# A change to a kernel

A Trainium2 kernel in raw Bass. Each change is traced through the code before it is run; then its result is given, and at the end why.

## The inputs

From the reference program:

~~~python
D_MODEL = 1024
BATCH = 1
SEQ = 512
DEPTH = 2
GRID_W = 64
Q_BLOCK = 128
N_BRANCHES = 4
BRANCH_WIDTH = 256
A_Q_HEADS = 4
A_KV_HEADS = 2
A_HEAD_DIM = 64
ROPE_THETA = 10000.0
SSM_HEADS = 4
SSM_HEAD_DIM = 64
SSM_GROUPS = 2
SSM_STATE = 128
SSM_CONV = 5
SSM_CHUNK = 128
DIFF_HEADS = 4
DIFF_QK_DIM = 32
DIFF_V_DIM = 64
REL_BUCKETS = 32
REL_MAX_DIST = 128
SGU_GROUPS = 4
SGU_GROUP_DIM = 64
SGU_CHUNK = 128
N_EXPERTS = 16
EC_CAPACITY = 2
D_FF_EXPERT = 1024
PLE_DIM = 256
EPS = 1e-6
IN_SIZES = (
    A_Q_HEADS * A_HEAD_DIM, A_KV_HEADS * A_HEAD_DIM, A_KV_HEADS * A_HEAD_DIM,
    SSM_HEADS * SSM_HEAD_DIM, SSM_HEADS * SSM_HEAD_DIM,
    SSM_GROUPS * SSM_STATE, SSM_GROUPS * SSM_STATE, SSM_HEADS, SSM_HEADS,
    DIFF_HEADS * 2 * DIFF_QK_DIM, DIFF_HEADS * 2 * DIFF_QK_DIM, DIFF_HEADS * DIFF_V_DIM,
    2 * SGU_GROUPS * SGU_GROUP_DIM,
)
IN_WIDTH = sum(IN_SIZES)
CONV_CH = SSM_HEADS * SSM_HEAD_DIM + 2 * SSM_GROUPS * SSM_STATE
HEAD_DIM = 64
BLOCK = 128
def setup_inputs(seed=0):
    out = dict(first_inputs(seed))
    for name, value in second_inputs(seed + 1).items():
        if name != "x":
            out[name + "_2"] = value
    return out
def setup_inputs(seed=0):
    import zlib
    import numpy as np
    out = dict(_drawn_inputs(seed))
    spreads = {}
    factors = {'g_qnorm': 8.0,
     'g_knorm': 8.0,
     'd_skip': 3.976,
     'g_sgu': 2.807,
     'b_spatial': 2.767,
     'g_ple': 4.825,
     'norm_g_2': 8.0,
     'b_ada_2': 6.608,
     'sinks_2': 64.0,
     'w_br_a_2': 2.898,
     'w_br_b_2': 2.775}
    for name, (base, spread) in spreads.items():
        noise = np.random.default_rng([zlib.crc32(name.encode()), seed]).standard_normal(out[name].shape)
        drawn = base * np.exp(spread * noise) if base else spread * noise
        out[name] = __import__('jax').numpy.asarray(drawn.astype(out[name].dtype))
    for name, factor in factors.items():
        out[name] = (out[name] * factor).astype(out[name].dtype)
    return out
~~~

## The kernel

This version passes the check below. Parts that the changes do not touch are left out, as marked.

~~~python
from contextlib import ExitStack
import itertools
import math
import numpy as np
import concourse.bass as bass
from concourse import mybir
F32 = mybir.dt.float32
F32R = mybir.dt.float32r
ACT = mybir.ActivationFunctionType
ALU = mybir.AluOpType
AX_X = mybir.AxisListType.X
P = 128
S = 512
# ... lines 14 to 29 left out
SIGNALS = [
# ... lines 31 to 38 left out
    "stage_a", "stage_b", "stage_c", "stage_d", "stage_e", "stage_f", "stage_g", "stage_h", "pool_ready",
    "slab_landed_0", "slab_landed_1", "slab_landed_2", "slab_hi", "slab_lo", "dense_ready", "dense_scalar", "dense_vector", "rotated",
    "relu_used", "side_landed_0", "side_landed_1", "gate_done", "merged_sum", "merged_hi", "x_loaded", "sink_done",
    "stick_logits", "stick_log", "stick_ln", "stick_sums", "stick_subtracted", "stick_copied", "stick_probs", "stick_output", "stick_taken",
# ... lines 43 to 46 left out
        self.bank = 0
# ... lines 48 to 54 left out
class Tally:
    def __init__(self):
        self.counts, self.name, self.value = {}, None, 0
    def add(self, name):
        self.name = name
        self.value = self.counts[name] = self.counts.get(name, 0) + 1
        return 1
def mixer_kernel(nc, a, out):
    with ExitStack() as ctx:
# ... lines 64 to 91 left out
        T = sb("work", [P, 6144])
# ... lines 93 to 99 left out
        PS = ctx.enter_context(nc.psum_tensor("ps", [P, 8, 512], F32))
# ... lines 101 to 121 left out
        def load_constants():
# ... lines 123 to 125 left out
            with nc.Block() as block:
# ... lines 127 to 142 left out
                def _(e):
                    for c in range(2):
                        e.wait_ge(s["stage_c"], c + 1)
                        e.activation(rows[:, c, :], PS[0:4, c, :], ACT.Copy).then_inc(s["stage_b"], 1)
                    e.wait_ge(s["landed_0"], 32)
                    e.activation(ident_once[:, :], ident, ACT.Copy).then_inc(s["hi_ready"], 1)
                    e.activation(neg_lt_once[:, :], neg_lt, ACT.Copy).then_inc(s["hi_ready"], 1)
# ... lines 150 to 159 left out
        def turn_to_float32(e, s, n, scale_col=None, bias_col=None):
            for j in range(n):
# ... lines 162 to 165 left out
                if scale_col is None:
                    ins = e.activation(dst, src, ACT.Copy)
                elif bias_col is None:
                    ins = e.activation(dst, src, ACT.Copy, scale=scale_col[:, j:j + 1])
# ... lines 170 to 172 left out
        def scaled_hi(e, s, n, scale_col):
            for j in range(n):
                e.wait_ge(s["turned"], j + 1)
                e.activation(T_hi[:, j, :], PS[:, j % 4, :], ACT.Copy, scale=scale_col[:, j:j + 1]).then_inc(s["turned_taken_scalar"], 1)
# ... lines 177 to 194 left out
        def norm_stage(loads, scale_col, bias_col=None, experts_of=None, save=False, slabs=None, ple=None):
# ... lines 196 to 198 left out
            with nc.Block() as block:
# ... lines 200 to 219 left out
                def _(e):
                    st = Tally()
                    e.activation(root, ident[:, 0:4], ACT.Sqrt).then_inc(s["scalar_step"], st.add("scalar_step"))
                    for t in range(2):
                        e.wait_ge(s[st.name], st.value)
                        e.activation(junk, X[:, t, :], ACT.Square, accum_out=ssq[:, t:t + 1]).then_inc(s["scalar_step"], st.add("scalar_step"))
                    e.wait_ge(s[st.name], st.value)
                    e.activation(junk[:, 0:1], ssq[:, 0:1], ACT.Copy).then_inc(s["squares_ready"], 1)
# ... lines 228 to 230 left out
                    for t in range(2, NT):
                        e.activation(U[:, t, :], X[:, t, :], ACT.Copy, scale=rstd[:, t:t + 1]).then_inc(s["scaled_by_scalar"], 1)
                    if loads:
                        e.wait_ge(s["inputs_loaded"], 16 * len(loads))
                    if ple is not None:
                        e.wait_ge(slot_loaded[0], EXPERT_LOADS + 16)
                        e.activation(W_hi[:, 0, :], landing[:, 0, :], ACT.Copy).then_inc(s["slab_hi"], 1)
# ... lines 238 to 241 left out
                    if slabs is not None:
                        e.wait_ge(s["slab_landed_0"], 16)
                        e.activation(ring_hi[:, 0, :], ring_land[:, 0, :], ACT.Copy).then_inc(s["slab_hi"], 1)
                @block.vector
                def _(e):
                    st = Tally()
                    for t in range(2, NT):
                        if t > 2:
                            e.wait_ge(s[st.name], st.value)
                        e.tensor_tensor_reduce(squares, X[:, t, :], X[:, t, :], 1.0, 0.0, ALU.mult, ALU.add, ssq[:, t:t + 1]).then_inc(s["vector_step"], st.add("vector_step"))
                    e.wait_ge(s[st.name], st.value)
# ... lines 253 to 279 left out
        def split_hi(e, s, kh, width):
            n = 4 * width
            e.activation(W_hi[:, kh, 0:n], landing[:, kh, 0:n], ACT.Copy).then_inc(s["hi_ready"], 1)
# ... lines 283 to 287 left out
        def rope_tile(e, s, st, step, x, heads, parts, table, t, tmp_a, tmp_b):
# ... lines 289 to 297 left out
            e.wait_ge(s[st.name], st.value)
# ... lines 299 to 305 left out
        def front_stage(l):
# ... lines 307 to 365 left out
            with nc.Block() as block:
# ... lines 367 to 546 left out
                def _(e):
                    st = Tally()
                    def to_hi(q):
# ... lines 550 to 553 left out
                        e.activation(ring_hi[:, q % 3, :], ring_land[:, q % 3, :], ACT.Copy).then_inc(s["slab_hi"], 1)
                    def evict(o):
                        e.wait_ge(s["dense_ready"], step_of_tile(o) + 1)
                        src = PS[:, o % 4, :]
                        t = (o - 6) % 4
                        if o < 6:
                            e.activation(x_pad[:, o, 2:514], src, ACT.Copy).then_inc(s["dense_scalar"], 1)
                        elif o < 10:
                            e.activation(Z[:, t, Z_Z:Z_Z + 256], src[:, 0:256], ACT.Copy, scale=0.5)
                            e.activation(Z[:, t, C_V:C_V + 256], src[:, 256:512], ACT.Copy).then_inc(s["dense_scalar"], 1)
                        elif o < 14:
                            e.activation(Z[:, t, A_QK:A_QK + 512], src, ACT.Copy).then_inc(s["dense_scalar"], 1)
                        elif o < 18:
                            e.activation(Z[:, t, D_UV:D_UV + 512], src, ACT.Copy).then_inc(s["dense_scalar"], 1)
                        else:
                            e.activation(Z[:, o - 18, C_Q:C_Q + 512], src, ACT.Copy).then_inc(s["dense_scalar"], 1)
# ... lines 570 to 579 left out
                    def take_tokens(t):
                        e.wait_ge(s["turned"], t + 1)
                        e.activation(tok[:, t, :], PS[:, 4 + t, :], ACT.Copy).then_inc(s["turned_taken_scalar"], 1)
# ... lines 583 to 587 left out
                    e.activation(dt_hi[:, :, :], dt_land.rearrange("p (k n) -> p k n", k=KD), ACT.Copy).then_inc(s["hi_ready"], 1)
# ... lines 589 to 593 left out
                    e.activation(dt_T, PS[0:8, 7, :], ACT.Copy).then_inc(dt_taken, 1)
                    e.wait_ge(s["inputs_loaded"], 80)
                    e.activation(ea, alog, ACT.Exp).then_inc(s["scalar_step"], st.add("scalar_step"))
                    evict(0)
                    e.wait_ge(s["stage_a"], 1)
                    e.activation(sp, dtx, ACT.Abs).then_inc(s["scalar_step"], st.add("scalar_step"))
                    e.wait_ge(s[st.name], st.value)
                    e.activation(sp, sp, ACT.Exp, scale=-1.0).then_inc(s["scalar_step"], st.add("scalar_step"))
                    e.wait_ge(s[st.name], st.value)
                    e.activation(sp, sp, ACT.Ln, bias=1.0).then_inc(s["stage_b"], 1)
                    evict(1)
                    evict(2)
# ... lines 606 to 608 left out
                    evict(3)
                    for i in range(4):
                        decay_exp(i)
                    evict(4)
# ... lines 613 to 615 left out
                    evict(5)
# ... lines 617 to 625 left out
                    evict(6)
                    for t in range(NT):
                        take_tokens(t)
                    evict(7)
                    evict(8)
                    to_hi(6)
                    evict(9)
# ... lines 633 to 635 left out
                    evict(10)
                    evict(11)
                    to_hi(8)
                    evict(12)
                    square(0)
                    evict(13)
# ... lines 642 to 648 left out
                    for o in range(14, 18):
                        evict(o)
                    e.wait_ge(s["merged_sum"], 3)
                    for o in range(18, 21):
                        evict(o)
                    e.wait_ge(s["merged_sum"], 4)
                    evict(21)
# ... lines 656 to 672 left out
                def _(e):
# ... lines 674 to 687 left out
                    def take_rows(i):
                        d, t = pairs[i]
                        rows = PS[:, 4 + (i + 1) % 4, :].rearrange("p (h n) -> p h n", h=4)
                        last = 0 if d else P - 1
                        e.wait_ge(s["stage_g"], i + 1)
                        inner(e.tensor_copy(r_last[:, d, t, :], rows[:, :, last]))
# ... lines 694 to 774 left out
                    e.tensor_tensor(dtx, PS[:, 6, 0:32].rearrange("p (t c) -> p t c", t=NT), dtb.unsqueeze(1).to_broadcast([P, NT, 8]), ALU.add).then_inc(s["stage_a"], 1)
# ... lines 776 to 846 left out
        def embedding_stage(l):
# ... lines 848 to 850 left out
            with nc.Block() as block:
# ... lines 852 to 895 left out
                def _(e):
# ... lines 897 to 900 left out
                    def add(q):
                        for t in range(NT):
                            d = X[:, t, q * 512:(q + 1) * 512]
                            e.wait_ge(s["exp_done"], NT * q + t + 1)
                            if q:
                                e.wait_ge(s["side_ready"], t + 1)
                            e.tensor_tensor(tmp[:, t, :], sg[:, t, :], PS[:, 4 + t, :], ALU.mult).then_inc(s["gate_used"], st.add("gate_used"))
                            e.wait_ge(s[st.name], st.value)
                            e.tensor_tensor(d, d, tmp[:, t, :], ALU.add).then_inc(s["vector_step"], st.add("vector_step"))
# ... lines 910 to 914 left out
                    e.wait_ge(s[st.name], st.value)
# ... lines 916 to 935 left out
        def route_stage(l):
# ... lines 937 to 944 left out
            with nc.Block() as block:
# ... lines 946 to 952 left out
                def _(e):
# ... lines 954 to 961 left out
                    ins.then_inc(s["stage_a"], 1)
# ... lines 963 to 971 left out
                def _(e):
                    e.wait_ge(s["product_ready"], 1)
                    e.activation(scores_T, PS[0:N_EXP, 3, :], ACT.Copy).then_inc(s["product_taken"], 1)
# ... lines 975 to 977 left out
                    e.activation(aff_T, PS[0:N_EXP, 1, :], ACT.Copy).then_inc(s["stage_e"], 1)
# ... lines 979 to 982 left out
                def _(e):
# ... lines 984 to 987 left out
                    e.wait_ge(s["stage_a"], 1)
                    scores = PS[:, 0, 0:NT * N_EXP].rearrange("p (t n) -> p t n", t=NT)
                    e.tensor_reduce(mx, scores, AX_X, ALU.max).then_inc(s["vector_step"], st.add("vector_step"))
                    e.wait_ge(s[st.name], st.value)
# ... lines 992 to 994 left out
                    e.wait_ge(s[st.name], st.value)
                    e.reciprocal(inv, sm).then_inc(s["vector_step"], st.add("vector_step"))
                    e.wait_ge(s[st.name], st.value)
# ... lines 998 to 1000 left out
                    for _r in range(CAP // 8):
                        e.wait_ge(s[st.name], st.value)
                        e.max(top, left).then_inc(s["vector_step"], st.add("vector_step"))
                        e.wait_ge(s[st.name], st.value)
                        e.match_replace(left, top, left, -1.0).then_inc(s["vector_step"], st.add("vector_step"))
                    e.wait_ge(s[st.name], st.value)
                    e.tensor_scalar(mask, left, 0.0, None, ALU.is_lt).then_inc(s["vector_step"], st.add("vector_step"))
                    e.wait_ge(s[st.name], st.value)
                    e.wait_ge(s["pool_ready"], 1)
                    e.tensor_tensor_scan(rank, ones_row, mask, 0.0, ALU.mult, ALU.add).then_inc(s["vector_step"], st.add("vector_step"))
                    e.wait_ge(s[st.name], st.value)
                    e.tensor_tensor(rank, rank, mask, ALU.mult).then_inc(s["vector_step"], st.add("vector_step"))
                    e.wait_ge(s[st.name], st.value)
# ... lines 1014 to 1016 left out
                    e.wait_ge(s[st.name], st.value)
                    choose(e, 0).then_inc(s["vector_step"], st.add("vector_step"))
                    e.wait_ge(s[st.name], st.value)
        def expert_stage(l, gain_col):
# ... lines 1021 to 1026 left out
            with nc.Block() as block:
# ... lines 1028 to 1044 left out
                def _(e):
                    def gather(i):
                        for k in range(KD):
# ... lines 1048 to 1050 left out
                            if k % 4 == 3:
                                ins.then_inc(s["stage_a"], 1)
                    def pair(i2, par, last):
# ... lines 1054 to 1085 left out
                        if not last:
# ... lines 1087 to 1104 left out
                def _(e):
                    with e.Fori(0, n_pairs) as i:
                        e.wait_ge(s["rotated"], i + 1)
                        e.activation(spread[:, :], PS[:, 4, :], ACT.Copy).then_inc(s["output_ready"], 1)
# ... lines 1109 to 1111 left out
                        e.activation(hid_T[:, 0:512], PS[:, 6, :], ACT.Copy).then_inc(s["stage_f"], 1)
                        e.wait_ge(s["weights_free"], i * 12 + 12)
                        e.wait_ge(s["pool_ready"], i + 1)
                        e.activation(result_hi[:, :, :], PS[:, 4:6, :], ACT.Copy, scale=slot_weight).then_inc(s["output_taken"], 1)
                @block.vector
                def _(e):
                    def take_gathered(i):
                        for b in range(2):
                            e.wait_ge(s["stage_a"], i * 2 + (b + 1))
                            e.tensor_tensor(xe[:, 4 * b:4 * b + 4, :], PS[:, 6 + b, :].rearrange("p (k n) -> p k n", k=4),
                                            gain_col[:, 4 * b:4 * b + 4].unsqueeze(2).to_broadcast([P, 4, P]), ALU.mult).then_inc(s["stage_b"], 1)
                    def pair(i, last):
# ... lines 1124 to 1127 left out
                        if not last:
# ... lines 1129 to 1138 left out
                        if not last:
# ... lines 1140 to 1142 left out
                            d = X[:, t, half * 512:(half + 1) * 512]
                            e.wait_ge(s["side_ready"], i * 8 + (q + 1))
                            e.tensor_tensor(d, d, PS[:, q % 4, :], ALU.add).then_inc(s["stage_h"], 1)
                    take_gathered(0)
                    with e.Fori(0, n_pairs - 1) as i:
                        pair(i, False)
                    pair(n_pairs - 1, True)
        modulation_cols, shift_col, scale_col2 = small[:, 136:152], small[:, 136:144], small[:, 144:152]
        sink_row = small[:, 176:184]
        BRT2 = R[:, 0:6144].rearrange("p (k n) -> p k n", k=12)
        def layer2_stage(l):
            s = signals.stage()
            Xf = X[:, :, :].rearrange("p t d -> p (t d)")
            def tiles(ap, n):
                return ap.rearrange("p (c n) -> p c n", c=n)
            cq_T, ck_T, cv = tiles(Zr[:, 0:2048], 4), tiles(Zr[:, 2048:4096], 4), tiles(Zr[:, 4096:6144], NT)
            aq_T, ak_T, av = cq_T, ck_T, cv
            bq_T, bk_T, bv = tiles(Xf[:, 0:2048], 4), Xf[:, 2048:2560], tiles(Xf[:, 2560:3072], NT)
            iq_T, ik_T = tiles(R[:, 6144:7168], 2), R[:, 7168:7680]
            side = R[:, 6144:7168].rearrange("p (b k n) -> p b k n", b=2, k=4)
            keep = {1: Xf[:, 3072:3328], 2: Zr[:, 10240:10624], 3: Zr[:, 10624:11136]}
            ikw, bv_T, rot = Zr[:, 6144:6656], Zr[:, 6656:7168], [Zr[:, 7168:7680], Xf[:, 3584:4096]]
            dup_rot = Zr[:, 10624:11136]
            th = tiles(Zr[:, 7680:8704], 2)
            ln, wt = tiles(T[:, 0:2560], 2), tiles(T[:, 2560:5120], 2)
            relu = tiles(T[:, 5120:6144], 2)
            sg = tiles(T[:, 5120:6144], 2)
            Pr, Sl, PT = tiles(T[:, 0:2048], 4), tiles(T[:, 2048:4096], 4), tiles(T[:, 4096:5120], 2)
            row_out, tmp_out = T[:, 0:1024], T[:, 1024:1536].rearrange("p (b n) -> p b n", b=2)
            nmax, rsum, rinv, extra, mx = (small[:, 64 * i + 192:64 * i + 256] for i in range(5))
            top = small[:, 0:8]
# ... lines 1174 to 1179 stand in the diff
                counts[name] += 1
                return name, counts[name]
            def step(kind, taker, gives=None, **kw):
                taken = counted("dense_scalar" if taker == "S" else "dense_vector")
                if kind == "silu":
                    kw["sigmoid"] = counted("dense_scalar")[1]
                    kw["n"] = len(silus)
                    kw["before"] = silus[-2] if len(silus) >= 2 else None
                    silus.append(taken[1])
                steps.append(dict(kind=kind, taken=taken, by=taker, **kw))
                if kind in ("rope", "dup_add"):
                    taken = counted("rotated")
                    steps[-1]["rotated"] = taken[1]
                if gives is not None:
                    ready[gives] = taken
                    given_at[gives] = len(steps) - 1
                return len(steps) - 1
            given_at, slab_cols = {}, []
            def weights(cols):
                slab_cols.append(cols)
                return len(slab_cols) - 1
            def copy_pair(name, first, dst, by, scale=1.0):
                q = weights(name)
                for h in range(2):
                    step("copy", by[h], (name, first + h), slab=q, half=h, dst=dst[:, first + h, :], rows=P, scale=scale)
            def silu(k, q, h):
                step("silu", "V", ("silu", k), slab=q, half=h, dst=BRT2[:, k, :], rows=P)
            def token_quarter(name, half, dst, by):
                q = weights(name)
                for t in range(NT):
# ... lines 1210 to 1276 left out
            stops = [(h * head + at, what, h) for h in range(8) for at, what in ((0, "logits"), (0, "front"), (67, "logs"), (150, "sums"), (167, "subtract"), (200, "back"))]
# ... lines 1278 to 1366 left out
            z_ps = flat[:, 1024:2304]
# ... lines 1368 to 1388 left out
            with nc.Block() as block:
# ... lines 1390 to 1420 left out
                def _(e):
# ... lines 1422 to 1480 left out
                    def logits(h):
# ... lines 1482 to 1486 left out
                        for kb in (0, 1, 3, 2):
                            e.matmul(z_ps[:, cols(kb, kb)], ck_T[r0:r0 + 64, p, kb * P:(kb + 1) * P], cq_T[r0:r0 + 64, p, kb * P:], start=kb != 3, stop=False, skip_group_check=True)
                        for kb in (0, 1, 3, 2):
                            first = cols(kb, kb).start
                            ins = e.matmul(z_ps[:, first:first + P], ident_once[:, :], neg_lt_once[:, :], start=False, stop=True, skip_group_check=True)
                        ins.then_inc(s["stick_logits"], 1)
                    def sums(h):
                        e.wait_ge(s["stick_ln"], h + 1)
                        for kb in (0, 1, 3, 2):
                            for jb in range(kb, NT):
                                ins = e.matmul(z_ps[:, cols(kb, jb)], minus_tri if jb == kb else minus_ones, ln[:, h % 2, cols(jb, jb)], start=jb == kb, stop=jb == NT - 1)
                        ins.then_inc(s["stick_sums"], 1)
                    def weigh(h):
# ... lines 1500 to 1505 left out
                        for kb in range(NT):
                            ins = e.matmul(PS[r0:r0 + 64, 7, kb * P:], cv[:, kb, h * 64:(h + 1) * 64], wt[:, h % 2, cols(kb, kb)], start=kb == 0, stop=kb == NT - 1)
                        ins.then_inc(s["stick_output"], 1)
# ... lines 1509 to 1565 left out
                def _(e):
                    st_ = Tally()
                    evicted, last = set(), -1
                    def to_hi(q):
# ... lines 1570 to 1573 left out
                        e.activation(ring_hi[:, q % 3, :], ring_land[:, q % 3, :], ACT.Copy).then_inc(s["slab_hi"], 1)
                    def merged_to_hi(c):
                        e.wait_ge(s["gate_done"], KD + c + 1)
                        e.activation(merged2_hi[:, c, :], merged2[:, c, :], ACT.Copy, scale=0.5).then_inc(s["merged_hi"], 1)
                    def dense(i):
                        if i in starts and starts[i] + 1 < slabs:
                            to_hi(starts[i] + 1)
                        evict(i - 1)
                    def evict(i):
                        if i < 0 or i in evicted:
                            return
                        evicted.add(i)
                        st = steps[i]
                        kind, b = st["kind"], bank_of[i]
                        if kind not in ("silu", "gate") and st["by"] != "S":
                            return
                        e.wait_ge(s["dense_ready"], made[i])
                        if kind == "copy":
                            e.activation(st["dst"], PS[0:st["rows"], b, :], ACT.Copy, scale=st["scale"]).then_inc(s["dense_scalar"], 1)
                        elif kind == "tok":
                            e.activation(st["dst"], PS[:, b, 0:256], ACT.Copy).then_inc(s["dense_scalar"], 1)
                        elif kind == "turn_bv":
                            e.activation(bv, PS[:, b, :].rearrange("p (t n) -> p t n", t=NT), ACT.Copy).then_inc(s["dense_scalar"], 1)
                        elif kind == "silu":
                            if st["before"] is not None:
                                e.wait_ge(s["dense_vector"], st["before"])
                            e.activation(th[:, st["n"] % 2, :], PS[:, b, :], ACT.Tanh, scale=0.5).then_inc(s["dense_scalar"], 1)
                        elif kind == "dots":
                            j, n = st["j"], (st["t"] + 1) * P
                            if j >= 2:
                                e.wait_ge(s["relu_used"], j - 1)
                            e.activation(relu[:, j % 2, 0:n], PS[:, b, 0:n], ACT.Relu).then_inc(s["dense_scalar"], 1)
                        elif kind == "gate":
                            g = st["g"]
                            if 2 <= g < KD + 2:
                                e.wait_ge(s["gate_used"], g - 1)
                            elif g >= KD + 2:
                                e.wait_ge(s["gate_done"], g - 1 - KD)
                            e.activation(sg[:, g % 2, :], PS[:, b, :], ACT.Tanh, scale=0.5).then_inc(s["dense_scalar"], 1)
                            if g > 16:
                                merged_to_hi(g - 17)
# ... lines 1615 to 1630 stand in the diff
                    def back(h):
                        e.wait_ge(s["stick_subtracted"], h + 1)
                        e.activation(wt[:, h % 2, :], wt[:, h % 2, :], ACT.Exp).then_inc(s["stick_probs"], 1)
                    def attend(j):
                        def exps(x):
                            job = jobs[x]
                            n = width(x)
                            if x == 0:
                                e.wait_ge(s["inputs_loaded"], 16)
                            for hh in range(2):
                                u = unit(x, hh)
                                if x >= 2:
                                    e.wait_ge(s["probs_turned"], u - 3)
                                e.wait_ge(s["max_ready"], u + 1)
                                e.activation(Pr[:, u % 4, 0:n], Sl[:, u % 4, 0:n], ACT.Exp, bias=nmax[:, u:u + 1], accum_out=rsum[:, u:u + 1]).then_inc(s["exp_done"], 1)
                                if job["sinks"] is not None:
                                    h = job["sinks"][hh]
                                    e.activation(extra[:, u:u + 1], sink_row[:, h:h + 1], ACT.Exp, bias=nmax[:, u:u + 1]).then_inc(s["sink_done"], 1)
                        def take_probs(x):
                            n = width(x)
                            for hh in range(2):
                                u = unit(x, hh)
                                e.wait_ge(s["probs_turned"], u + 1)
                                if x:
                                    e.wait_ge(s["output_ready"], x)
                                e.activation(PT[:, hh, 0:n], PS[:, 4 + hh, 0:n], ACT.Copy).then_inc(s["probs_turned_taken"], 1)
                        if 1 <= j < J + 1:
                            exps(j - 1)
                        if 2 <= j < J + 2:
                            take_probs(j - 2)
                    for what, n in order:
                        if what == "dense":
                            dense(n)
                            last = n
                        elif what == "front":
                            evict(last)
                            front(n)
                        elif what == "back":
                            evict(last)
# ... lines 1670 to 1673 left out
                def _(e):
                    st_ = Tally()
                    evicted, last = set(), -1
# ... lines 1677 to 1682 left out
                    def inner(ins):
                        ins.then_inc(s["vector_step"], st_.add("vector_step"))
                    def dense(i):
                        if i in starts and starts[i] + 1 < slabs:
                            to_lo(starts[i] + 1)
                        evict(i - 1)
                    def evict(i):
# ... lines 1690 to 1696 left out
                        if kind == "rope":
# ... lines 1698 to 1701 left out
                            e.wait_ge(s[st_.name], st_.value)
# ... lines 1703 to 1729 left out
                            e.wait_ge(s[ready[("iw",)][0]], ready[("iw",)][1])
                            if j:
                                e.wait_ge(s["relu_used"], j)
                            if h == 0:
                                e.tensor_scalar(keep[t], relu[:, j % 2, 0:n], iw[:, t, 0:1], None, ALU.mult).then_inc(s["relu_used"], 1)
                            else:
                                e.scalar_tensor_tensor(keep[t], relu[:, j % 2, 0:n], iw[:, t, h:h + 1], keep[t], ALU.mult, ALU.add).then_inc(s["relu_used"], 1)
                            if h == 3:
                                e.wait_ge(s["relu_used"], j + 1)
                                inner(e.tensor_tensor(keep[t][:, t * P:n], keep[t][:, t * P:n], neg_ge, ALU.add))
                        elif kind == "gate":
                            g, n, c = st["g"], st["n"], st["c"]
                            e.wait_ge(s["dense_scalar"], st["taken"][1])
                            e.wait_ge(s["side_ready"], g + 1)
                            if g < KD:
                                e.scalar_tensor_tensor(merged2[:, c, :], sg[:, g % 2, :], 1.0, PS[:, 7, :], ALU.add, ALU.mult).then_inc(s["gate_used"], 1)
                                return
                            e.scalar_tensor_tensor(sg[:, g % 2, :], sg[:, g % 2, :], 1.0, PS[:, 7, :], ALU.add, ALU.mult).then_inc(s["gate_used"], 1)
                            if g > 16:
                                merged_to_lo(g - 17)
                            e.wait_ge(s["gate_used"], g + 1)
                            if g >= 2 * KD:
                                e.wait_ge(s["gate_done"], g + 1 - 2 * KD)
                            e.tensor_tensor(merged2[:, c, :], merged2[:, c, :], sg[:, g % 2, :], ALU.add).then_inc(s["gate_done"], 1)
                            if g == 23:
                                merged_to_lo(7)
                        elif kind == "out":
                            t, c = st["t"], slice((st["i"] // 4) * 256, (st["i"] // 4 + 1) * 256)
                            if st["i"] == 0:
                                e.wait_ge(s["x_loaded"], 32)
# ... lines 1760 to 1767 stand in the diff
                        e.wait_ge(s["stick_sums"], h + 1)
                        e.tensor_tensor(wt[:, h % 2, :], wt[:, h % 2, :], z_ps, ALU.add).then_inc(s["stick_subtracted"], 1)
                    def gate_stick(h):
                        r0 = 64 * (h % 2)
                        e.wait_ge(s["stick_output"], h + 1)
                        await_tile(e, ("silu", 8 + h // 2))
                        d = BRT2[r0:r0 + 64, 8 + h // 2, :]
                        e.scalar_tensor_tensor(d, d, 0.5, PS[r0:r0 + 64, 7, :], ALU.mult, ALU.mult).then_inc(s["stick_taken"], 1)
                    def attend(j, early):
                        def finish(x):
                            e.wait_ge(s["output_ready"], x + 1)
                            await_tile(e, ("silu", jobs[x]["tile"]))
                            d = BRT2[:, jobs[x]["tile"], :]
                            e.scalar_tensor_tensor(d, d, 0.5, PS[:, 6, :], ALU.mult, ALU.mult).then_inc(s["output_taken"], 1)
                        def normalize(x):
                            n = width(x)
                            u = unit(x, 0)
                            two = slice(u, u + 2)
                            e.wait_ge(s["exp_done"], u + 2)
                            total = rsum
                            if jobs[x]["sinks"] is not None:
                                e.wait_ge(s["sink_done"], u + 2)
                                inner(e.tensor_tensor(mx[:, two], rsum[:, two], extra[:, two], ALU.add))
                                e.wait_ge(s[st_.name], st_.value)
                                total = mx
                            inner(e.reciprocal(rinv[:, two], total[:, two]))
                            e.wait_ge(s[st_.name], st_.value)
                            for hh in range(2):
                                e.tensor_scalar(Pr[:, (u + hh) % 4, 0:n], Pr[:, (u + hh) % 4, 0:n], rinv[:, u + hh:u + hh + 1], None, ALU.mult).then_inc(s["probs_ready"], 1)
                        def maxima(x):
# ... lines 1798 to 1802 left out
                            if x >= 16:
                                e.wait_ge(s[st_.name], st_.value)
# ... lines 1805 to 1809 left out
                            for hh in range(2):
                                col = slice(u + hh, u + hh + 1)
                                e.wait_ge(s["logits_taken"], u + hh + 1)
                                if job["sinks"] is None:
                                    e.tensor_reduce(nmax[:, col], Sl[:, (u + hh) % 4, 0:n], AX_X, ALU.max, negate=True).then_inc(s["max_ready"], 1)
                                else:
                                    h = job["sinks"][hh]
                                    inner(e.tensor_reduce(mx[:, col], Sl[:, (u + hh) % 4, 0:n], AX_X, ALU.max))
                                    e.wait_ge(s[st_.name], st_.value)
                                    e.tensor_scalar(nmax[:, col], mx[:, col], sink_row[:, h:h + 1], -1.0, ALU.max, ALU.mult).then_inc(s["max_ready"], 1)
                        if early:
                            if 2 <= j < J + 2:
                                normalize(j - 2)
                            return
                        if 4 <= j and (j - 4) % 4 == 3 and j - 4 < J:
                            finish(j - 4)
                        if 1 <= j < J + 1:
                            maxima(j - 1)
                    def pick(r):
                        t, first = rounds[r]
                        v = keep[t]
                        for _r in range(2):
                            e.wait_ge(s[st_.name], st_.value)
                            inner(e.max(top, v))
                            e.wait_ge(s[st_.name], st_.value)
                            inner(e.match_replace(v, top, v, TAKEN))
                        if first + 2 == P // 8:
                            e.wait_ge(s[st_.name], st_.value)
                            inner(e.tensor_scalar(v, v, -2e38, NEG, ALU.is_gt, ALU.mult))
                    for what, n in order_vector:
# ... lines 1840 to 1845 stand in the diff
                            after_logs(n)
                        elif what == "subtract":
                            evict(last)
                            subtract(n)
                        elif what == "weigh":
                            gate_stick(n - 1)
                            gate_stick(n)
                        elif what in ("attend", "normalize"):
                            attend(n, what == "normalize")
                        elif what == "rounds":
                            pick(n)
                    dense(len(steps))
                    e.wait_ge(s[st_.name], st_.value)
        late_branch = (1, 3, 0, 2)
        def late_slab(l, q):
            return a["w_branch_gate"][l, 4 * late_branch[q // 4] + q % 4, :, :] if q < 16 else a["w_out"][l, q - 16, :, :]
        def late_stage(l):
            s = signals.stage()
            Z = z_view(IN1)
            BRT = R[:, 0:4096].rearrange("p (k n) -> p k n", k=8)
            sums = X[:, :, :].rearrange("p t d -> p (t d)").rearrange("p (c n) -> p c n", c=KD)
            def tiles(ap, n):
                return ap.rearrange("p (c n) -> p c n", c=n)
            QK, Pr, PT, sg = tiles(T[:, 0:2048], 4), tiles(T[:, 2048:4096], 4), tiles(T[:, 4096:5120], 2), tiles(T[:, 5120:6144], 2)
            side = rope_T[:, :, :].rearrange("p c (k n) -> p c k n", k=2)
            wide = [Z[:, t, 1024:1536] for t in range(NT)]
            qk_gain, sq, rope, turn_tmp = tiles(T[:, 2048:2432], 6), T[:, 2432:2816], T[:, 2816:3328].rearrange("p (c t n) -> p c t n", c=2, t=NT), T[:, 3328:3712]
            ws, wst = tiles(T[:, 4096:4608], 4), tiles(T[:, 4608:5120], 4)
            residual = [R[:, 4096 + D * t:4096 + D * (t + 1)] for t in range(3)] + [T[:, 0:D]]
            junk, sgu_gain = Z[:, 0, 512:768], Z[:, 1, 512:768]
# ... lines 1876 to 1930 left out
            turn(("q", 0), A_QK, QK[:, 0, :], "S", after=("stage_a", NT))
# ... lines 1932 to 1975 left out
            with nc.Block() as block:
# ... lines 1977 to 2115 left out
                def _(e):
                    st_ = Tally()
                    evicted, last = set(), -1
                    def to_hi(q):
# ... lines 2120 to 2123 left out
                        e.activation(ring_hi[:, q % 3, :], ring_land[:, q % 3, :], ACT.Copy).then_inc(s["slab_hi"], 1)
                    def merged_to_hi(c):
                        e.wait_ge(s["merged_sum"], c + 1)
                        e.activation(merged_hi[:, c, :], sums[:, c, :], ACT.Copy, scale=0.5).then_inc(s["merged_hi"], 1)
                    def evict(i):
                        if i < 0 or i in evicted:
                            return
                        evicted.add(i)
                        st = steps[i]
                        if st["by"] != "S":
                            return
                        e.wait_ge(s["dense_ready"], i + 1)
                        if st["kind"] == "turn":
                            e.activation(st["dst"], PS[:, i % 2, :], ACT.Copy).then_inc(s["dense_scalar"], 1)
                        else:
                            g = st["g"]
                            if g >= 2:
                                e.wait_ge(s["gate_done"], g - 1)
                            e.activation(sg[:, g % 2, :], PS[:, i % 2, :], ACT.Tanh, scale=0.5).then_inc(s["dense_scalar"], 1)
                            if g > 24:
                                merged_to_hi(g - 25)
                            if g == 31:
                                merged_to_hi(7)
                    def dense(i):
                        if i in starts and starts[i] + 1 < slabs:
                            to_hi(starts[i] + 1)
                        evict(i - 1)
                    def attend(j):
# ... lines 2152 to 2161 left out
                        def take_probs(x):
                            if x < 8:
                                for hh in range(2):
# ... lines 2165 to 2167 left out
                                    e.activation(PT[:, hh, :], PS[:, 4 + hh, :], ACT.Copy).then_inc(s["probs_turned_taken"], 1)
# ... lines 2169 to 2171 left out
                            e.activation(PT[:, x % 2, :], PS[:, 4 + x % 2, :], ACT.Copy).then_inc(s["probs_turned_taken"], 1)
# ... lines 2173 to 2180 left out
                    for what, n in order:
                        if what == "dense":
                            dense(n)
                            last = n
# ... lines 2185 to 2188 left out
                        elif what == "gelu_b":
                            evict(last)
# ... lines 2191 to 2204 left out
                        elif what == "diff_a":
                            evict(last)
                            root(o_root, o_var, 3)
                @block.vector
                def _(e):
                    st_ = Tally()
                    evicted, last = set(), -1
                    def inner(ins):
                        ins.then_inc(s["vector_step"], st_.add("vector_step"))
                    def after_inner():
                        e.wait_ge(s[st_.name], st_.value)
# ... lines 2216 to 2221 left out
                    def evict(i):
                        if i < 0 or i in evicted:
                            return
                        evicted.add(i)
                        st = steps[i]
                        kind, b = st["kind"], i % 2
                        if kind == "gate":
                            g, c = st["g"], st["c"]
                            v = sg[:, g % 2, :]
                            e.wait_ge(s["dense_scalar"], st["taken"][1])
                            e.wait_ge(s["side_ready"], g + 1)
                            if g < KD:
                                e.scalar_tensor_tensor(sums[:, c, :], v, 1.0, PS[:, 7, :], ALU.add, ALU.mult).then_inc(s["gate_used"], 1)
                                e.wait_ge(s["gate_used"], g + 1)
                                e.sem_inc(s["gate_done"], 1)
                                return
                            e.scalar_tensor_tensor(v, v, 1.0, PS[:, 7, :], ALU.add, ALU.mult).then_inc(s["gate_used"], 1)
                            if g > 24:
                                merged_to_lo(g - 25)
                            e.wait_ge(s["gate_used"], g + 1)
                            e.tensor_tensor(sums[:, c, :], sums[:, c, :], v, ALU.add).then_inc(s["gate_done"], 1)
                            if g >= 24:
                                e.wait_ge(s["gate_done"], g + 1)
                                e.sem_inc(s["merged_sum"], 1)
                            if g == 31:
                                merged_to_lo(7)
                            return
                        if st["by"] != "V":
                            return
                        e.wait_ge(s["dense_ready"], i + 1)
                        if kind == "turn":
                            e.tensor_copy(st["dst"], PS[:, b, :]).then_inc(s["dense_vector"], 1)
                        elif kind == "spatial":
                            g = st["g"]
                            u = Z[:, :, D_UV + g * 64:D_UV + (g + 1) * 64]
                            e.scalar_tensor_tensor(u, PS[:, b, 0:256].rearrange("p (t n) -> p t n", t=NT), bs[:, g:g + 1], u, ALU.add, ALU.mult).then_inc(s["dense_vector"], 1)
                        else:
                            cols = slice((st["i"] // 4) * 256, (st["i"] // 4 + 1) * 256)
                            if st["i"] == 0:
                                e.wait_ge(s["x_loaded"], 16 * NT)
                            e.tensor_tensor(X[:, st["t"], cols], residual[st["t"]][:, cols], PS[:, b, 0:256], ALU.add).then_inc(s["dense_vector"], 1)
                    def dense(i):
                        if i in starts and starts[i] + 1 < slabs:
                            to_lo(starts[i] + 1)
                        evict(i - 1)
# ... lines 2267 to 2320 left out
                    def qk_scale(t):
# ... lines 2322 to 2327 left out
                        rope_tile(e, s, st_, "vector_step", qk, 6, 2, rope, t, sq, turn_tmp)
                        after_inner()
                        e.sem_inc(s["stage_a"], 1)
# ... lines 2331 to 2338 left out
                    for what, n in order:
                        if what == "dense":
                            dense(n)
                            last = n
# ... lines 2343 to 2406 left out
        def row_norm_stage(gain_name, store):
# ... lines 2408 to 2411 left out
            with nc.Block() as block:
                @block.sync
                def _(e):
# ... lines 2415 to 2419 left out
                    if store:
                        for t in range(NT):
                            e.wait_ge(s["stage_a"], t + 1)
# ... lines 2423 to 2425 left out
                def _(e):
                    st = Tally()
                    for t in range(NT):
                        if t:
                            e.wait_ge(s[st.name], st.value)
# ... lines 2431 to 2434 left out
                def _(e):
# ... lines 2436 to 2441 left out
                    for t in range(NT):
                        e.scalar_tensor_tensor(X[:, t, :], X[:, t, :], rstd[:, t:t + 1], gain, ALU.mult, ALU.mult).then_inc(s["stage_a"], 1)
                    e.wait_ge(s["stage_a"], NT)
# ... lines 2445 to 2506 left out
def kernel(**inputs):
# ... lines 2508 to 2562 left out
    for name, value in laid.items():
        arr = _np.ascontiguousarray(value)
# ... lines 2565 to 2570 left out
~~~

## The check

Each version is built for the chip and then run in the instruction-level simulator with its race detector on. The run must end, and the outputs must be finite and agree with the reference within bounds. A version can fail by a data race, a semaphore race, a deadlock, NaN or inf, wrong values, a read of memory that it has not written, or a refusal by the build. The simulator fills memory that was never written with NaN and refuses most reads of bytes that still belong to an earlier tile.

## Change 1, to the kernel above

~~~diff
--- before.py
+++ after.py
@@ -1174,6 +1174,7 @@
             iw = small[:, 8:24].rearrange("p (t h) -> p t h", t=NT)
             landed = [s["slab_landed_0"], s["slab_landed_1"], s["slab_landed_2"]]
             side_landed = [s["side_landed_0"], s["side_landed_1"]]
+            stick_read = s["stage_a"]
             steps, ready, silus = [], {}, []
             counts = {"dense_scalar": 0, "dense_vector": 0, "rotated": 0}
             def counted(name):
@@ -1615,16 +1616,13 @@
                             if g == 23:
                                 merged_to_hi(7)
                     def front(h):
-                        e.wait_ge(s["stick_logits"], h + 1)
+                        e.preload_act_table_set("natural_log_exp_and_others")
                         v = ln[:, h % 2, :]
                         if h >= 2:
                             e.wait_ge(s["stick_sums"], h - 1)
-                            e.wait_ge(s["stick_output"], h - 1)
-                        z = wt[:, h % 2, :]
-                        e.activation(z, z_ps, ACT.Copy).then_inc(s["stick_copied"], 1)
-                        e.wait_ge(s["stick_copied"], h + 1)
-                        e.activation(v, z, ACT.Abs).then_inc(s["scalar_step"], st_.add("scalar_step"))
-                        e.wait_ge(s[st_.name], st_.value)
+                        e.wait_ge(s["stick_logits"], h + 1)
+                        e.activation(v, z_ps, ACT.Abs).then_inc(stick_read, 1)
+                        e.wait_ge(stick_read, h + 1)
                         e.activation(v, v, ACT.Exp, scale=-1.0).then_inc(s["scalar_step"], st_.add("scalar_step"))
                         e.wait_ge(s[st_.name], st_.value)
                         e.activation(v, v, ACT.Ln, bias=1.0).then_inc(s["stick_log"], 1)
@@ -1760,8 +1758,14 @@
                             e.tensor_tensor(tmp_out[:, i % 2, :], PS[:, b, 0:256], row_out[:, c], ALU.mult).then_inc(s["dense_vector"], 1)
                             e.wait_ge(s["dense_vector"], st["taken"][1])
                             inner(e.tensor_tensor(X[:, t, c], X[:, t, c], tmp_out[:, i % 2, :], ALU.add))
+                    def copy_logits(h):
+                        if h >= 2:
+                            e.wait_ge(s["stick_output"], h - 1)
+                        e.wait_ge(stick_read, h + 1)
+                        e.tensor_copy(wt[:, h % 2, :], z_ps).then_inc(s["stick_copied"], 1)
                     def after_logs(h):
                         v = ln[:, h % 2, :]
+                        e.wait_ge(s["stick_copied"], h + 1)
                         e.wait_ge(s["stick_log"], h + 1)
                         e.scalar_tensor_tensor(v, wt[:, h % 2, :], 0.0, v, ALU.max, ALU.add).then_inc(s["stick_ln"], 1)
                     def subtract(h):
@@ -1840,6 +1844,9 @@
                         if what == "dense":
                             dense(n)
                             last = n
+                        elif what == "front":
+                            evict(last)
+                            copy_logits(n)
                         elif what == "logs":
                             if n >= 2:
                                 gate_stick(n - 2)
~~~

### Trace

1. The diff, hunk by hunk.
 - Hunk 1 adds `stick_read = s["stage_a"]`, a name for a stage semaphore.
 - Hunk 2, scalar `front(h)`: adds a table preload. Drops the wait on `stick_output`, the ACT copy `z_ps` to `wt[h%2]` and the wait on `stick_copied`. `Abs` now reads `z_ps` into `ln[h%2]` and increments `stick_read`.
 - Hunk 3, vector: adds `copy_logits(h)`, which waits `stick_output`, then `stick_read`, and copies `z_ps` to `wt[h%2]`, incrementing `stick_copied`. `after_logs` gains a wait on `stick_copied`.
 - Hunk 4: the vector loop handles `"front"` with `evict(last)` and `copy_logits(n)`.

2. Semaphore values.
 `stick_read` gets one increment per head from ACT, 1 to 8, with waits at h+1 on ACT and vector. `stick_copied` has a single producer again, now vector, with values 1 to 8; head 0 waits 1, head 4 waits 5, head 7 waits 8. Could `stage_a` have another user in this stage? None appears in the printed lines of `layer2_stage`; `row_norm_stage` and others use it through their own `signals.stage()`. Lines 1390-1480 and 1210-1388 are omitted, so only the printed code can be judged. Nothing printed supplies a competing increment.

3. The ACT chain.
 Head 0: wait `stick_logits` 1, Abs writes `ln[0]`, wait `stick_read` 1, Exp, wait `scalar_step`, Ln increments `stick_log`. Each same-engine read-after-write has its semaphore. The removed Abs increment of `scalar_step` goes with its `st_.add`, so the Tally stays consistent: Exp is now the only add here, and the following wait uses that value. For head 2, `ln[0]` was last read by PE `sums(0)`; `e.wait_ge(s["stick_sums"], h - 1)` waits 1. For head 7, slot 1 was last read by `sums(5)` and the wait is 6. Vector wrote `ln[h%2]` in `after_logs(h-2)`, which precedes those sums through `stick_ln`. The write is ordered.

4. Overwriting `wt` without the ACT wait on `stick_output`.
 ACT no longer writes `wt` in `front`. Its remaining write is `back(h)`, after `stick_subtracted` h+1. Vector's `copy_logits(h)` waits `stick_output` h-1 before its own write: head 2 waits 1, meaning `weigh(0)` finished; head 7 waits 6, meaning `weigh(5)` finished. Then copy, `after_logs`, `subtract`, and only then `back(h)`. So ACT inherits the order against PE's `weigh(h-2)` through vector. The previous `back(h-2)` Exp on `wt` also precedes `weigh(h-2)` by `stick_probs` (that wait sits in omitted lines 1500-1505), hence precedes the new copy. For heads 0 and 1 the slots have no earlier stick user.

5. Vector's own sequence on `wt`.
 `copy_logits(0)` writes columns 2560 to 3839 of `T`. `after_logs(0)` now has `e.wait_ge(s["stick_copied"], h + 1)` before its read, which matters because the automatic DRAIN after each VectorE op does not make same-engine data visible. `subtract(0)` then reads and writes `wt` on the same engine, later in order than that satisfied wait. It also waits `stick_sums` 1. All 1280 elements are written before the first read, so there is no NaN exposure.

6. PSUM banks.
 `z_ps = flat[:, 1024:2304]` covers banks 2, 3 and half of 4. A collision of ACT and vector reads is a real hardware error, as the Trainium skill's PSUM page states, reads against reads included. Does the vector copy overlap Abs? The line `e.wait_ge(stick_read, h + 1)` holds the copy until the Abs has completed. Exp and Ln touch SBUF only. Does PE overwrite while vector copies? `sums(h)` begins with `e.wait_ge(s["stick_ln"], h + 1)`; that increment comes from `after_logs(h)`, which followed `stick_copied` and `stick_log`. So both readers are finished. `logits(h+1)` has its waits in omitted lines 1482-1486; it must follow `subtract(h)`, the last reader, and the new copy lies before that on vector. The banks of dense steps are given by omitted code (`bank_of`). The copy lengthens the time `z_ps` is occupied, but it stays inside the span ending at `subtract`.

7. Operand legality.
 `tensor_copy(wt[:, h % 2, :], z_ps)` is PSUM fp32 to SBUF fp32, one tensor input, `[128,1280]` on both sides. `subtract` already reads the same `z_ps` on the same engine. `activation(v, z_ps, ACT.Abs)` has the same source shape as the removed Copy.

8. The preload.
 `"natural_log_exp_and_others"` is named by the Trainium skill's ScalarE page as holding exp and ln, with abs filler in every set. Tanh evictions between fronts may need another set, whose load the back end is described as inserting. Whether the `preload_act_table_set` call has preconditions is not stated there; it touches no tensor. Residual risk only.

9. Deadlock.
 Does vector reach `"front"`? `stops` has `"front"` at offset 0 and `"logs"` at 67. `order_vector` is built in omitted lines; its printed branches take the same tags, so `"front"` precedes `"logs"` if it is not filtered out. Trip h=0: PE logits, ACT Abs, vector copy, ACT Exp and Ln, vector `after_logs(0)`, PE sums, vector subtract. No back edge. Trip h=4: vector at front waits for `weigh(2)`. That needs `back(2)` on ACT, hence `subtract(2)`, earlier on vector. If `weigh(2)` also needs bank 7 free, the earlier `gate_stick(0)` was issued at logs 2 and `gate_stick(1)` at logs 3, both before front 4. Trip h=7 waits on `weigh(5)` with the gates up to 4 issued at logs 6. It closes.

10. The early `evict(last)` on vector.
 A silu there waits on ACT's Tanh; ACT executes its own `evict(last)` before `front(n)`, so that Tanh does not depend on the vector copy. ACT's silu wait names `silus[-2]`, already evicted. The `evicted` set prevents a second eviction at the next dense step. Ropes and dots take earlier-produced tiles. No new cycle follows.

11. Numerics.
 `|z|` comes from the same fp32 values that were formerly copied first, and the copy is fp32. max(z,0)+ln(1+exp(-|z|)) is unchanged.

12. Weighing.
 No certain or possible fault was found in printed lines. The riskiest new access is the vector read of banks 2 to 4 beside ACT and PE; `e.wait_ge(stick_read, h + 1)` closes it against ACT, and the `stick_copied` wait ahead of `stick_ln` closes it against PE. The remaining doubts are the hidden use of `stage_a`, the contents of `order_vector`, and the preload call. The forecast is a pass.

Verdict before the run: it passes the check (chance of passing: 84 in 100).

### Result

The version passed the check. It also gave the right result on a Trainium2 chip.

## Why change 1 passed

A near version failed with a data race:

~~~text
PsumBankConflict: PSUM bank conflict (core 0): Activation READ(ps) and the earlier DVE READ(ps) both use PSUM bank 2, partitions 0-31, and nothing orders them: the earlier instruction is DVE instruction #1672 and engine Activation is only synchronized with DVE instructions through #1671.
Prior Instruction I-12274 : DVE TensorCopy wait:S[stick_logits_0]>=1 out=[dt.float32@work_set+2560:[[6144, 128], [1, 1280]]] in=[dt.float32@ps_set+1024:[[4096, 128], [1, 1280]]]  update:S[stick_copied_0]++1
[cut]
~~~

From that version to this one:

~~~diff
--- before.py
+++ after.py
@@ -1175,4 +1175,5 @@
             landed = [s["slab_landed_0"], s["slab_landed_1"], s["slab_landed_2"]]
             side_landed = [s["side_landed_0"], s["side_landed_1"]]
+            stick_read = s["stage_a"]
             steps, ready, silus = [], {}, []
             counts = {"dense_scalar": 0, "dense_vector": 0, "rotated": 0}
@@ -1621,6 +1622,6 @@
                             e.wait_ge(s["stick_sums"], h - 1)
                         e.wait_ge(s["stick_logits"], h + 1)
-                        e.activation(v, z_ps, ACT.Abs).then_inc(s["scalar_step"], st_.add("scalar_step"))
-                        e.wait_ge(s[st_.name], st_.value)
+                        e.activation(v, z_ps, ACT.Abs).then_inc(stick_read, 1)
+                        e.wait_ge(stick_read, h + 1)
                         e.activation(v, v, ACT.Exp, scale=-1.0).then_inc(s["scalar_step"], st_.add("scalar_step"))
                         e.wait_ge(s[st_.name], st_.value)
@@ -1761,5 +1762,5 @@
                         if h >= 2:
                             e.wait_ge(s["stick_output"], h - 1)
-                        e.wait_ge(s["stick_logits"], h + 1)
+                        e.wait_ge(stick_read, h + 1)
                         e.tensor_copy(wt[:, h % 2, :], z_ps).then_inc(s["stick_copied"], 1)
                     def after_logs(h):
~~~

The easiest place to break is the pair of reads of `z_ps`, elements 1024 to 2303 of `ps`: banks 2 and 3 and half of bank 4. ScalarE's `Abs` and VectorE's `tensor_copy` both need them once `logits(h)` is done. The `Abs` carries `.then_inc(stick_read, 1)`, and `copy_logits` holds the copy with `e.wait_ge(stick_read, h + 1)`, so the copy starts only after the `Abs` has completed.

In the near version the `Abs` incremented `scalar_step` and the copy waited for `stick_logits` and, from head 2 on, for `stick_output`, but for nothing that the `Abs` raises. Its message shows this for head 0: the DVE TensorCopy with `wait:S[stick_logits_0]>=1` and an Activation read of `ps` in bank 2, unordered. That the Activation instruction is this `Abs` is likely, since the cut message does not print it.

The deciding rule stands in the message and in the Trainium skill's PSUM page: two engines may not use one bank and quadrant at once, reads included.

Against PE, `after_logs` waits for `stick_copied` and `stick_log` before its instruction increments `stick_ln`, and `sums(h)` waits for `stick_ln` before it overwrites the banks. The older kernel had only ScalarE read the fresh logits, so no such pair existed there.

The trace in hindsight. The forecast was right. Step 6 decided it: it asked whether the copy overlaps the `Abs` and closed that with `e.wait_ge(stick_read, h + 1)`. Step 2 on other users of `stage_a`, step 4 on `weigh`, step 6 on `logits` and `bank_of`, step 9 on `order_vector` and part of step 10 rested on left-out lines. The pass settles for the simulator that these orders hold and that no deadlock arises. The build accepted the preload of step 8, and the separate chip run gave the right result.

To carry over. When a PSUM read moves to a second engine while another engine still reads the same banks, check that a semaphore raised by one reader's own instruction holds back the other; a shared wait on the producer does not order them.
